# A change to a kernel

A Trainium2 kernel in raw Bass. Each change is traced through the code before it is run; then its result is given, and at the end why.

## The inputs

From the reference program:

~~~python
D_MODEL = 1024
BATCH = 1
SEQ = 512
DEPTH = 2
CHUNK = 64
Q_BLOCK = 128
N_MIXERS = 2
ATTN_HEADS = 8
ATTN_HEAD_DIM = 64
ATTN_WIDTH = ATTN_HEADS * 2 * ATTN_HEAD_DIM
ROPE_DIM = ATTN_HEAD_DIM // 4
ROPE_THETA = 500000.0
CONV_WIDTH = 3
CONV_CH = D_MODEL
D_FF = -(-8 * D_MODEL // (3 * 256)) * 256
ALPHA = (2 * DEPTH) ** 0.25
BETA = (8 * DEPTH) ** -0.25
N_ATTN_LAYERS = (DEPTH + 1) // 2
N_CONV_LAYERS = DEPTH // 2
LN_EPS = 1e-5
NEG_INF = -1e30
DEPTH_2 = 1
N_HEADS_ATTN = 8
N_KV_HEADS = 2
HEAD_DIM_ATTN = 64
ATTN_GROUP = N_HEADS_ATTN // N_KV_HEADS
WINDOW = 128
ATTN_BLOCK = WINDOW
N_REL_BUCKETS = 32
REL_MAX_DISTANCE = 128
N_HEADS_MLSTM = 4
HEAD_DIM_MLSTM = 128
MLSTM_CHUNK = 64
CONV_WIDTH_2 = 5
ATTN_Q_W = N_HEADS_ATTN * HEAD_DIM_ATTN
ATTN_KV_W = N_KV_HEADS * HEAD_DIM_ATTN
MLSTM_W = N_HEADS_MLSTM * HEAD_DIM_MLSTM
MLSTM_GATE_W = 2 * 2 * N_HEADS_MLSTM
MERGE_W = 2 * D_MODEL
D_IN_PROJ = sum(IN_SPLITS)
N_GROUPS = 4
EXPERTS_PER_GROUP = 8
TOP_K_EXPERT = 2
def setup_inputs(seed=0):
    out = dict(first_inputs(seed))
    for name, value in second_inputs(seed + 1).items():
        if name != "x":
            out[name + "_2"] = value
    return out
def setup_inputs(seed=0):
    import zlib
    import numpy as np
    out = dict(_drawn_inputs(seed))
    spreads = {}
    factors = {'attn_lambda_q2': 5.712,
     'attn_subln_g': 2.909,
     'norm1_g_2': 3.376,
     'attn_q_gain_2': 6.664,
     'attn_k_gain_2': 7.375,
     'attn_sink_2': 8.0,
     'mlstm_conv_b_2': 18.733,
     'mlstm_out_gain_2': 4.933,
     'merge_b_2': 7.072,
     'norm2_g_2': 2.704,
     'b_router_group_2': 3.343,
     'b_router_expert_2': 3.149}
    for name, (base, spread) in spreads.items():
        noise = np.random.default_rng([zlib.crc32(name.encode()), seed]).standard_normal(out[name].shape)
        drawn = base * np.exp(spread * noise) if base else spread * noise
        out[name] = __import__('jax').numpy.asarray(drawn.astype(out[name].dtype))
    for name, factor in factors.items():
        out[name] = (out[name] * factor).astype(out[name].dtype)
    return out
~~~

## The kernel

This version passes the check below. Parts that the changes do not touch are left out, as marked.

~~~python
import math
from contextlib import ExitStack, contextmanager
import numpy as np
import concourse.bass as bass
from concourse import mybir
F32 = mybir.dt.float32
F32R = mybir.dt.float32r
I32 = mybir.dt.int32
U32 = mybir.dt.uint32
ALU = mybir.AluOpType
ACT = mybir.ActivationFunctionType
AX_X = mybir.AxisListType.X
P = 128
SEQ = 512
TILES = SEQ // P
D = 1024
DC = D // P
BANKF = 512
HEADS = 8
DH = 64
# ... lines 21 to 30 left out
DH2 = 64
KVH = 2
GROUP = HEADS // KVH
NREL = 2 * P + 2 * P
BUCKETS = 32
MH = 4
TAPS = 5
PADT = TAPS // 2
QW, KVW, MW = 512, 128, 512
# ... lines 40 to 49 left out
HALFB = P // 2
MORE = 16
UNITS = EXPERTS + MORE
PAIRS = UNITS // 2
SLOTS = 12
ROUND = 8388608.0
# ... lines 56 to 61 stand in the diff
    def add(self, k=1):
        self.n += k
        return self.now
    @property
    def now(self):
        return self.start + self.n
    def mod(self, m):
        return (self.first + self.n) % m
@contextmanager
def turns(eng, n, per):
    if isinstance(n, int) and n < 1:
        return
    first = {c: c.now for c in per}
    with eng.Fori(0, n) as i:
# ... lines 76 to 78 left out
        for c, k in per.items():
            assert c.n == k, (c.sem, c.n, k)
    for c, k in per.items():
        c.start, c.n, c.first = first[c] + n * k, 0, first[c] + n * k
def groups(eng, n, per, body):
    if n >= 2:
        with turns(eng, n // 2, {c: 2 * k for c, k in per.items()}) as i:
            body(i * 2)
            body(i * 2 + 1)
    if n % 2:
        body(n - 1)
def build(nc, A, out):
    ctx = ExitStack()
    with ctx:
        base = (nc.sbuf_base + 63) // 64 * 64
        at = [base]
        def place(name, shape, dt, where=at):
            size = int(np.prod(shape[1:])) * 4
            t = nc.alloc_sbuf_tensor_at(name, shape, dt, offset=where[0])
            where[0] += (size + 31) // 32 * 32
            return t
        def sem(name):
            return ctx.enter_context(nc.semaphore(name))
        wraw = place("wraw", [P, RING, 2, BANKF], F32)
        whi = place("whi", [P, RING, 2, BANKF], F32R)
        wlo = place("wlo", [P, RING, 2, BANKF], F32R)
        xhi = place("xhi", [P, DC, SEQ], F32R)
        xlo = place("xlo", [P, DC, SEQ], F32R)
# ... lines 107 to 109 left out
        ident = place("ident", [P, P], F32)
# ... lines 111 to 113 left out
        nmax = place("nmax", [P, 2, 2], F32)
        lsum = place("lsum", [P, 2, 2], F32)
        rsum = place("rsum", [P, 2, 2], F32)
# ... lines 117 to 142 left out
        ad = [arena]
        q2T = place("q2T", [P, HEADS // 2, SEQ], F32, ad)
        k2T = place("k2T", [P, KVH, SEQ], F32, ad)
        v2 = place("v2", [P, TILES, KVW], F32, ad)
        qkm = place("qkm", [P, 2 * MH, SEQ], F32, ad)
        vm = place("vm", [P, TILES * MH, P + 1], F32, ad)
# ... lines 149 to 154 stand in the diff
        ds2 = place("ds2", [P, 64], F32, ad)
        vecs = place("vecs", [P, 96], F32, ad)
        at2 = [ad[0]]
        relb = place("relb", [P, HEADS, 3 * P], F32, at2)
        am = [ad[0]]
        wt = place("wt", [P, 2, SEQ], F32, am)
        hacc = place("hacc", [P, TILES, MH, P], F32, am)
        ag = [tail]
        qn = place("qn", [P, TILES, BANKF], F32, ag)
        sq2 = place("sq2", [P, TILES, BANKF], F32, ag)
        ag = [tail]
        gwraw = place("gwraw", [P, DC, 16], F32, [tail + 16384])
        gwhi = place("gwhi", [P, DC, 4, 32], F32R, [tail + 16384 + 512])
        gwlo = place("gwlo", [P, DC, 4, 32], F32R, [tail + 16384 + 512 + 4096])
# ... lines 169 to 176 stand in the diff
        assert au[0] <= tail
        ar = [ad[0]]
        rwraw = place("rwraw", [P, DC, ROUTE], F32, ar)
        rwhi = place("rwhi", [P, DC, ROUTE], F32R, ar)
        rwlo = place("rwlo", [P, DC, ROUTE], F32R, ar)
# ... lines 182 to 221 left out
        before = gb[:, 1, 384:512]
# ... lines 223 to 228 left out
        relrows = nc.dram_tensor("relrows", [HEADS, P * NREL], F32, kind="Internal").ap()
        y2d = nc.dram_tensor("y2d", [TOP * SEQ, D], F32, kind="Internal").ap()
        x2d = nc.dram_tensor("x2d", [SEQ, D], F32, kind="Internal").ap()
        ps = ctx.enter_context(nc.psum_tensor("ps", [P, 8, BANKF], F32))
# ... lines 233 to 235 left out
        w_used = sem("w_used")
        acc_free = sem("acc_free")
# ... lines 238 to 240 left out
        xn_ready = sem("xn_ready")
# ... lines 242 to 276 left out
        rel_stored = sem("rel_stored")
        relb_in = sem("relb_in")
# ... lines 279 to 281 left out
        gw_split = sem("gw_split")
        n2_ms = sem("n2_ms")
        n2_sd = sem("n2_sd")
        n2_done = sem("n2_done")
        n2_turned = sem("n2_turned")
        gate_full = sem("gate_full")
        gate_arg = sem("gate_arg")
# ... lines 289 to 294 stand in the diff
        c2_full = sem("c2_full")
        c2_max = sem("c2_max")
        c2_exp = sem("c2_exp")
        c2_prob = sem("c2_prob")
        c2_turned = sem("c2_turned")
        c2_keptT = sem("c2_keptT")
        c2_out = sem("c2_out")
        ya_hi = sem("ya_hi")
        ya_lo = sem("ya_lo")
        cols_full = sem("cols_full")
        cols_kept = sem("cols_kept")
# ... lines 306 to 310 left out
        sw_ready = sem("sw_ready")
        num_full = sem("num_full")
        num_kept = sem("num_kept")
# ... lines 314 to 350 left out
        def sc2(k, w):
            return scr[:, 0, (k % 2) * 512:(k % 2) * 512 + w]
        def pT2(k, w):
            return scr[:, 1, (k % 2) * 512:(k % 2) * 512 + w]
# ... lines 355 to 361 left out
        def _(sp):
            pair = [0]
            loads = [Count(w_loaded[s]) for s in range(RING)]
            hi, lo = Count(w_hi), Count(w_lo)
# ... lines 366 to 376 left out
            def moe_loads(sp):
                wx = A["l_expert"]
                sp.wait_ge(w_used, pair[0])
                def load_experts(ea, eb, i=None):
                    for s in range(SLOTS):
                        if i is not None:
                            sp.wait_ge(m_used, i * SLOTS + (s + 1))
                        src = wx[bass.ds(eb if s % 2 else ea, 1), s // 2, :, :].rearrange("e p n -> p (e n)")
                        sp.dma_start(wexp[s][:, :], src).then_inc(m_loaded[s], 16)
                load_experts(0, 1)
                for t in range(TILES):
                    sp.wait_ge(xn_ready, 16 + t + 1)
                    sp.dma_start(x2d[t * P:(t + 1) * P, :], scr[:, t % 2, :]).then_inc(x2_stored[t % 2], 16)
                sp.wait_ge(routed, 1)
# ... lines 391 to 395 left out
                sp.wait_ge(y_stored, more * 16 + 32)
                for t in range(TILES):
                    for k in range(TOP):
                        sp.dma_start(wexp[2 * t + k][:, 0:D], y2d[k * SEQ + t * P:k * SEQ + (t + 1) * P, :]).then_inc(y_in[t], 16)
                for t in range(TILES):
                    sp.wait_ge(xn_ready, 20 + t + 1)
                    sp.dma_start(out[0, t * P:(t + 1) * P, :], hres[:, t, :]).then_inc(out_done, 16)
                sp.wait_ge(out_done, 16 * TILES)
# ... lines 404 to 411 left out
            def looped(n, parts):
                j0 = pair[0]
                with sp.Fori(0, n) as g:
                    for u in range(RING):
                        s = (j0 + u) % RING
                        sp.wait_ge(w_hi, g * RING + (j0 + u - RING + 1))
                        sp.wait_ge(w_lo, g * RING + (j0 + u - RING + 1))
                        for dst, src in parts(g, u, s):
                            sp.dma_start(dst, src).then_inc(w_loaded[s], 16)
                pair[0] += n * RING
            def ffn_stream(layer):
# ... lines 423 to 426 left out
                looped(FC // 2, lambda g, u, s: [(wraw[:, s, :, part * H:(part + 1) * H], w[:, 2 * u:2 * u + 2, bass.ds(g * H, H)])
                                                 for part, w in enumerate((wg, wu))])
                rows_stream(wd, FC)
            ffn_stream(0)
            wc = A["conv_w_in"][0].rearrange("(k p) (three n) -> p k three n", p=P, three=3)
            looped(DC, lambda g, u, s: [(wraw[:, s, :, part * P:(part + 1) * P], wc[:, 2 * u:2 * u + 2, part, bass.ds(g * P, P)])
                                        for part in range(3)])
            rows_stream(A["conv_w_out"][0].rearrange("(k p) n -> p k n", p=P), DC)
            ffn_stream(1)
            w2 = A["w_in_2"][0].rearrange("(k p) n -> p k n", p=P)
            def block_stream(w, c0, cols, chunks=DC):
# ... lines 438 to 443 stand in the diff
            block_stream(w2, COL_VM, MW)
            block_stream(w2, COL_OM, MW)
            looped(4, lambda g, u, s: [(wraw[:, s, :, :], w2[:, 2 * u:2 * u + 2, bass.ds(g * BANKF + COL_MG, BANKF)])])
            wba = A["w_branch_attn_2"][0].rearrange("(k p) n -> p k n", p=P)
            wbm = A["w_branch_mlstm_2"][0].rearrange("(k p) n -> p k n", p=P)
            for half in range(2):
                block_stream(wba, half * BANKF, BANKF, 4)
                block_stream(wbm, half * BANKF, BANKF, 4)
# ... lines 452 to 455 left out
        def _(act):
            loads = [Count(w_loaded[s]) for s in range(RING)]
            hi, step = Count(w_hi), Count(act_step)
            used = Count(w_used)
            xthi = Count(xt_hi)
            sd = Count(sd_ready)
            def split(cols=BANKF, dmas=1, slot=None):
                s = hi.mod(RING)
                act.wait_ge(w_loaded[s], loads[s].add(16 * dmas))
                if hi.first + hi.n >= RING:
                    act.wait_ge(w_used, hi.now - (RING - 1))
                act.copy(whi[:, s, :, 0:cols], wraw[:, s, :, 0:cols]).then_inc(w_hi, 1)
                hi.add()
            def xt_split(t):
                act.wait_ge(xt_full, xthi.now + 1)
# ... lines 471 to 473 left out
            def roots(t):
                t_ = t
                act.wait_ge(ms_ready, sd.now + 1)
# ... lines 477 to 519 left out
            for k in range(U1 + 4):
                if k < U1:
# ... lines 522 to 526 left out
                    for c in range(2):
                        act.activation(prob[:, u % 2, c, 0:nk], ps[:, 2 * (u % 2) + c, 0:nk], ACT.Exp,
                                       bias=nmax[:, u % 2, c:c + 1],
# ... lines 530 to 562 left out
            def product_groups(n, dmas, cols, take, keep, next_split):
                per = {c: RING for c in (hi, used)} | {c: 1 for c in (free, kh, side)}
                per |= {c: 16 * dmas for c in loads}
                def body(g, following):
# ... lines 567 to 569 left out
                    act.wait_ge(acc_free, free.now)
                    par = free.mod(2)
                    take(par).then_inc(side_ready, 1)
                    side.add()
                    act.wait_ge(acc_free, free.add())
# ... lines 575 to 608 left out
            act.dma_start(vecs[:, :], A["l_vecs"]).then_inc(vec_in, 16)
            act.dma_start(cut[:, :, :], A["c_cut"]).then_inc(vec_in, 16)
            n2s = Count(n2_sd)
            def root2(cols):
                act.wait_ge(n2_ms, n2s.now + 1)
                act.activation(ds2[:, 0:cols], ds2[:, 0:cols], ACT.Sqrt).then_inc(n2_sd, 1)
                n2s.add()
            for _ in range(RING):
                split(cols=2 * KVW)
            root2(32)
# ... lines 619 to 666 stand in the diff
                    act.activation(sc2(k, w), sc2(k, w), ACT.Exp, bias=nmax[:, 0, k % 2:k % 2 + 1],
# ... lines 668 to 685 stand in the diff
                h, d = divmod(u, 2)
                act.wait_ge(mrow_full, u + 1)
                for si in range(TILES):
                    n = u * TILES + si
                    t0, t1 = ((si + 1) * P, SEQ) if d == 0 else (0, si * P)
                    if n >= 2:
                        act.wait_ge(sw_ready, n - 1)
                    a = acol[:, si, 64 * d + h:64 * d + h + 1]
                    dia = slice(si * P, (si + 1) * P)
                    if t1 > t0:
                        act.activation(wt[:, n % 2, t0:t1], ps[:, 4, t0:t1], ACT.Exp, bias=a).then_inc(wt_part, 1)
                    act.activation(wt[:, n % 2, dia], ps[:, 5, dia], ACT.Exp, bias=a).then_inc(wt_ready, 1)
            act.wait_ge(hm_ms, 1)
            act.activation(ds2[:, 0:16], ds2[:, 0:16], ACT.Sqrt).then_inc(hm_sd, 1)
            act.wait_ge(hm_gain, 1)
            act.copy(xhi[:, 4:8, :], scr4).then_inc(ym_hi, 1)
            for half in range(2):
                for _ in range(RING):
                    split()
                act.wait_ge(u_sum, half + 1)
                act.copy(uhi[:, 4 * half:4 * half + 4, :], mgs[:, 4 * half:4 * half + 4, :]).then_inc(u_hi, 1)
# ... lines 707 to 716 left out
            def keep_tokens(n):
                act.wait_ge(xg_turned, n + 1)
                act.copy(mx[:, :, :].rearrange("p (b c) n -> p b (c n)", b=2), ps[:, 4:6, :]).then_inc(mx_ready, 1)
            def gate(n):
# ... lines 721 to 723 left out
                act.activation(gsil[:, :], ps[:, 0, :], ACT.Silu).then_inc(g_silu, 1)
# ... lines 725 to 731 left out
        def _(pool):
            lo = Count(w_lo)
            def split(cols=BANKF, slot=None):
                s = lo.mod(RING)
                pool.wait_ge(w_hi, lo.now + 1)
                pool.tensor_tensor(wlo[:, s, :, 0:cols], wraw[:, s, :, 0:cols],
                                   whi[:, s, :, 0:cols].bitcast(F32), ALU.subtract).then_inc(w_lo, 1)
                lo.add()
            def splits(n, cols=BANKF):
                with turns(pool, n // RING, {lo: RING}):
                    for _ in range(RING):
                        split(cols)
                for _ in range(n % RING):
                    split(cols)
# ... lines 746 to 749 left out
            splits(FC // 2 * 4 + FC)
            splits(4)
            pool.wait_ge(gw_in, 16)
            pool.wait_ge(xn_ready, 4 * 4)
            pool.memset(gwhi[:, :, :, :].bitcast(F32), 0.0).then_inc(pool_step, 1)
            pool.memset(gwlo[:, :, :, :].bitcast(F32), 0.0).then_inc(pool_step, 1)
            pool.wait_ge(pool_step, 2)
            g4 = gwraw[:, :, :].rearrange("p k (q h) -> p k q h", h=4)
            pool.tensor_copy(gwhi[:, :, :, 0:4], g4).then_inc(pool_step, 1)
# ... lines 759 to 771 stand in the diff
            pool.tensor_copy(rwhi[:, :, :], rwraw[:, :, :]).then_inc(pool_step, 1)
            pool.wait_ge(pool_step, 4)
            pool.tensor_tensor(rwlo[:, :, :], rwraw[:, :, :], rwhi[:, :, :].bitcast(F32), ALU.subtract).then_inc(rw_split, 1)
            pool.wait_ge(w_lo, lo.now)
            pool.wait_ge(w_used, lo.now)
# ... lines 777 to 786 left out
            steps = Count(idx_now)
            def column(m, n):
                if steps.n or not isinstance(n, int):
                    pool.wait_ge(idx_now, steps.now)
                pool.tensor_copy(nowi[:, m, 0:1], idx[:, m, bass.ds(n, 1)]).then_inc(idx_now, 1)
                pool.wait_ge(idx_now, steps.add())
                pool.tensor_tensor(mark[:, :], ident[:, 0:1], ident[:, 0:1], ALU.mult).then_inc(idx_now, 1)
# ... lines 794 to 813 left out
        def _(dve):
            step = Count(dve_step)
            used, free, tfull = Count(w_used), Count(acc_free), Count(tile_full)
            ms, xn, xtlo = Count(ms_ready), Count(xn_ready), Count(xt_lo)
            gbs = Count(gb_in)
            def run(ins, count=step):
                ins.then_inc(count.sem, 1)
                dve.wait_ge(count.sem, count.add())
# ... lines 822 to 951 left out
            def product_groups(n, make, low):
                def body(g):
                    par = free.mod(2)
# ... lines 955 to 974 left out
            def gated(g, par):
                run(dve.tensor_tensor(upad[:, 2:2 + SEQ], scr[:, 0, 0:SEQ], ps[:, 4 * par + 1, :], ALU.mult))
                y = scr[:, 0, SEQ:2 * SEQ]
                tap = lambda k: cw[:, k, bass.ds(g, 1)]
# ... lines 979 to 990 left out
            def rms_tile(t, gain, base):
# ... lines 992 to 996 left out
                dve.wait_ge(sd_ready, ms.now)
# ... lines 998 to 1007 left out
            def head_norm(v, s, n, cols):
                run(dve.tensor_tensor(s, v, v, ALU.mult))
                run(dve.tensor_reduce(ds2[:, 0:n], s, AX_X, ALU.add))
                run(dve.tensor_scalar(ds2[:, 0:n], ds2[:, 0:n], 1.0 / DH2, RMS_EPS, ALU.mult, ALU.add), n2m)
                dve.wait_ge(n2_sd, n2m.now)
# ... lines 1013 to 1048 stand in the diff
                run(dve.scalar_tensor_tensor(R_(3, i), R_(0, f), 0.0, R_(2, f), ALU.min, ALU.subtract))
                run(dve.tensor_tensor_scan(rev(R_(4, i)), rev(R_(3, i)), rev(R_(5, i)), 0.0, ALU.add, ALU.add))
                run(dve.tensor_tensor(arow[i, :], R_(0, i), R_(4, i), ALU.subtract))
# ... lines 1052 to 1113 stand in the diff
                h, d = divmod(u, 2)
                if d == 0:
                    dve.wait_ge(st_full, h + 1)
                for si in range(TILES):
                    n = u * TILES + si
                    t0, t1 = (si * P, SEQ) if d == 0 else (0, (si + 1) * P)
# ... lines 1120 to 1160 left out
            for half in range(2):
                ga_, gm_ = mgs[:, 4 * half:4 * half + 4, :], mgs[:, 8 + 4 * half:12 + 4 * half, :]
                for g in (ga_, gm_):
                    par = free.mod(2)
# ... lines 1165 to 1298 left out
        def _(pe):
# ... lines 1300 to 1302 left out
            def pair_ready(ahead=0):
                pe.wait_ge(w_lo, pair.now + 1 + ahead)
            def three(dst, ahi, alo, bhi, blo, start, stop):
                pe.matmul(dst, ahi, bhi, start=start, stop=False)
                pe.matmul(dst, ahi, blo, start=False, stop=False)
                return pe.matmul(dst, alo, bhi, start=False, stop=stop)
# ... lines 1309 to 1326 left out
            def feature_group(banks, chunks=DC, first=0):
                par = free.mod(2)
                if free.first + free.n >= 2:
                    pe.wait_ge(acc_free, free.now - 1)
                for u in range(chunks // 2):
                    pair_ready()
                    s = pair.mod(RING)
                    for c in range(2):
                        k = 2 * u + c
                        for b in range(banks):
                            f = slice(b * P, (b + 1) * P)
                            mm = three(ps[:, 4 * par + b, :], whi[:, s, c, f], wlo[:, s, c, f],
                                       xhi[:, first + k, :], xlo[:, first + k, :], k == 0, k == chunks - 1)
                    mm.then_inc(w_used, 1)
                    pair.add()
                free.add()
# ... lines 1343 to 1353 left out
            def row_sums(ahi, alo, chunks):
                steps = [(k, half) for k in range(0, chunks, 2) for half in range(2)]
                body, last = steps[:-RING], steps[-RING:]
                for n, (k0, half) in enumerate(body):
                    pair_ready()
                    s = pair.mod(RING)
                    for c in range(2):
                        for t in range(TILES):
                            tok = slice(t * P, (t + 1) * P)
# ... lines 1363 to 1366 left out
                for t in range(TILES):
                    tok = slice(t * P, (t + 1) * P)
# ... lines 1369 to 1406 left out
            def scores(u):
# ... lines 1408 to 1411 left out
                for c in range(2):
                    part = slice(c * DH, (c + 1) * DH)
# ... lines 1414 to 1440 left out
            pe.wait_ge(o_kept, U1)
# ... lines 1442 to 1451 left out
            pe.wait_ge(acc_free, free.now)
# ... lines 1453 to 1456 left out
            ffn(normed)
            def token_cols(cols):
                if free.first + free.n >= 2:
                    pe.wait_ge(acc_free, free.now - 1)
                token_group(cols)
# ... lines 1462 to 1530 stand in the diff
                if d == 0:
                    if u:
                        pe.wait_ge(sw_ready, u * TILES)
                    for si in range(TILES):
                        mm = pe.matmul(ps[:, si, :], qkm[:, MH + h, si * P:(si + 1) * P], qkm[:, h, :], start=True, stop=True)
# ... lines 1536 to 1546 left out
                pe.wait_ge(sw_ready, (u + 1) * TILES)
                if u:
                    pe.wait_ge(num_kept, u)
                for t in range(TILES):
                    ss = range(t + 1) if d == 0 else range(t, TILES)
                    for si in ss:
                        mm = pe.matmul(ps[:, 6 + t // 2, (t % 2) * 129:(t % 2) * 129 + 129], scr4[:, si, t * P:(t + 1) * P],
                                       vm[:, si * MH + h, :], start=(si == ss[0]), stop=(si == ss[-1]))
                mm.then_inc(num_full, 1)
            pe.wait_ge(hm_done, 1)
            for h in range(MH):
# ... lines 1558 to 1563 stand in the diff
                    feature_group(4, 4, 4 * branch)
            pe.wait_ge(acc_free, free.now)
            pe.wait_ge(u_lo, 2)
            row_sums(uhi, ulo, DC)
            turn_normed(normed)
            pe.wait_ge(rw_split, 1)
            for t in range(TILES):
                tok = slice(t * P, (t + 1) * P)
# ... lines 1572 to 1597 left out
            def hidden(n):
# ... lines 1599 to 1601 left out
                for quad in range(2):
                    for bank in range(2):
                        s = 4 * quad + 2 * bank
                        for half in range(2):
                            pe.wait_ge(m_loaded[s + half], n * 16 + 16)
# ... lines 1607 to 1638 left out
V_QG, V_KG, V_GATE = 0, 1, 2
V_SINK = 3
V_CONVB = 11
V_OG = 19
V_MERGE = 23
V_CONV = 39
def buckets():
    rel = np.arange(NREL) - (2 * P - 1)
    half, exact = BUCKETS // 2, BUCKETS // 4
# ... lines 1648 to 1674 left out
        np.repeat(a.astype(np.float32).reshape(TILES, P, 1, HALF), 8, axis=2).transpose(1, 0, 2, 3))
# ... lines 1676 to 1683 left out
def layout(v):
# ... lines 1685 to 1688 left out
    vec[:, V_QG] = np.tile(v["attn_q_gain_2"][0], 2)
# ... lines 1690 to 1719 left out
~~~

## The check

Each version is built for the chip and then run in the instruction-level simulator with its race detector on. The run must end, and the outputs must be finite and agree with the reference within bounds. A version can fail by a data race, a semaphore race, a deadlock, NaN or inf, wrong values, a read of memory that it has not written, or a refusal by the build. The simulator fills memory that was never written with NaN and refuses most reads of bytes that still belong to an earlier tile. The race detector takes semaphore waits and drains, with what follows from them, as order. Queue order serves between TensorE's matmuls and transposes, except in the row-tile case below; on another engine it does not order a compute instruction's write after an earlier compute instruction's read, whatever the distance. It also counts as data races, when nothing orders them, two engines on one PSUM bank and 32-partition quadrant, reads included; two matmuls from different row tiles of one tiling mode into one bank and quadrant; and two Pool instructions in which different Q7 cores both read or both write the same 16 partitions, the cores being counted from each operand's start partition. A wait on an engine's compute instruction covers its earlier compute instructions. Most reads of SBUF or PSUM bytes last written under another tensor's name are refused, padding included.

## Change 1, to the kernel above

~~~diff
--- before.py
+++ after.py
@@ -56,6 +56,19 @@
 HUGE = 3e38
 RING = 4
 U1 = TILES * HEADS
+PARTS = (5, 4, 5, 4, 5, 4, 5)
+KM, VM, OM, MG = 0, 1, 2, 3
+def schedule():
+    steps = []
+    for g, n in enumerate(PARTS):
+        counts = (2, 2, 1, 2, 1) if n == 5 else (2, 2, 2, 2)
+        u = 0
+        for c in counts:
+            steps.append([(g, (u + i) // 2, (u + i) % 2) for i in range(c)])
+            u += c
+    return steps
+STEPS = schedule()
+ENDED = {sum(PARTS[:g + 1]): g for g in range(len(PARTS))}
 class Count:
     def __init__(self, sem):
         self.sem, self.start, self.n, self.first = sem, 0, 0, 0
@@ -149,6 +162,7 @@
         som = place("som", [P, TILES, MW], F32, ad)
         tail = ad[0]
         mgs = place("mgs", [P, 2 * DC, SEQ], F32, ad)
+        ad[0] += 128
         negM = place("negM", [P, SEQ], F32, ad)
         acol = place("acol", [P, TILES, 68], F32, ad)
         enm = place("enm", [P, TILES, 68], F32, ad)
@@ -169,8 +183,8 @@
         rows = place("rows", [P, 6, SEQ], F32, [tail])
         nmrow = place("nmrow", [P, SEQ], F32, [tail + 12288])
         arow = place("arow", [P, SEQ], F32, [tail + 14336])
-        cpad = place("cpad", [P, MH, SEQ + 2 * PADT], F32, [tail])
-        cacc = place("cacc", [P, 2, SEQ], F32, [tail + 16384 + 9216])
+        cpad = [place(f"cpad{m}", [P, MH, SEQ + 2 * PADT], F32, [tail + 16384 + m * 8256]) for m in range(2)]
+        assert tail + 16384 + 2 * 8256 <= tail + 32768 + 128
         au = [arena]
         uhi = place("uhi", [P, DC, SEQ], F32R, au)
         ulo = place("ulo", [P, DC, SEQ], F32R, au)
@@ -289,6 +303,10 @@
         gate_exp = sem("gate_exp")
         gate_ln = sem("gate_ln")
         gate_rows = sem("gate_rows")
+        q2_kept = sem("q2_kept")
+        qm_kept = sem("qm_kept")
+        bank_free = sem("bank_free")
+        ya_kept = sem("ya_kept")
         conv_done = sem("conv_done")
         conv_silu = sem("conv_silu")
         vm_kept = sem("vm_kept")
@@ -438,6 +456,11 @@
                 for k in range(0, chunks, 2):
                     load(lambda s: [(wraw[:, s, :, 0:cols], w[:, k:k + 2, c0:c0 + cols])])
             block_stream(w2, COL_Q, QW)
+            sp.wait_ge(rel_stored, 16)
+            sp.wait_ge(xn_ready, 16)
+            for h in range(HEADS):
+                src = relrows[h, P - 1:P - 1 + P * (NREL - 1)].rearrange("(q c) -> q c", c=NREL - 1)[:, 0:3 * P]
+                sp.dma_start(relb[:, h, :], src).then_inc(relb_in, 16)
             block_stream(w2, COL_K, 2 * KVW)
             block_stream(w2, COL_QM, MW)
             block_stream(w2, COL_QM + MW, MW)
@@ -619,48 +642,44 @@
             for _ in range(RING):
                 split()
             root2(8)
+            for _ in range(RING - 1):
+                split()
             for d in range(2):
                 f = slice(64 * d + 32, 64 * d + 36)
                 act.wait_ge(gate_arg, d + 1)
                 act.activation(rows[f, 1, :], rows[f, 1, :], ACT.Exp).then_inc(gate_exp, 1)
+            for d in range(2):
+                f = slice(64 * d + 32, 64 * d + 36)
                 act.wait_ge(gate_exp, d + 1)
                 act.activation(rows[f, 2, :], rows[f, 1, :], ACT.Ln, bias=1.0).then_inc(gate_ln, 1)
             act.wait_ge(vec_in, 32)
-            for m in range(2):
-                for _ in range(RING):
-                    split()
-                for c in range(MH):
-                    n = m * MH + c
-                    act.wait_ge(conv_done, n + 1)
-                    act.activation(qkm[:, n, :], cacc[:, n % 2, :], ACT.Silu, bias=vecs[:, V_CONVB + n:V_CONVB + n + 1]).then_inc(conv_silu, 1)
-            for _ in range(RING):
-                split()
-            for _ in range(RING):
-                split()
-            used.add(4 * 6)
-            free.add(6)
-            act.wait_ge(w_used, used.now)
-            par = free.mod(2)
-            act.wait_ge(acc_free, free.now)
-            act.activation(som[:, :, :], ps[:, 4 * par:4 * par + 4, :], ACT.Sigmoid).then_inc(acc_free, 1)
-            free.add()
-            def merge_gates(g, following):
-                for _ in range(RING):
-                    following()
-                act.wait_ge(w_used, used.add(RING))
-                par = free.mod(2)
+            used.add(4 * 3)
+            first = used.now
+            left = [4 * len(PARTS) - (RING - 1)]
+            def side_kept(g):
+                act.wait_ge(w_used, first + 4 * (g + 1))
                 for b in range(4):
-                    ins = act.activation(mgs[:, bass.ds(g * 4 + b, 1), :].rearrange("p c n -> p (c n)"), ps[:, 4 * par + b, :],
-                                         ACT.Sigmoid, bias=vecs[:, bass.ds(g * 4 + (V_MERGE + b), 1)])
-                ins.then_inc(acc_free, 1)
-                free.add()
-            groups(act, 3, {hi: RING, used: RING, free: 1} | {c: 16 for c in loads}, lambda g: merge_gates(g, lambda: split()))
-            merge_gates(3, lambda: split())
-            for k in range(4 * HEADS + 2):
-                if k < 4 * HEADS:
+                    if g == OM:
+                        ins = act.activation(som[:, b, :], ps[:, 4 + b, :], ACT.Sigmoid)
+                    else:
+                        n = 4 * (g - MG) + b
+                        ins = act.activation(mgs[:, n, :], ps[:, 4 + b, :], ACT.Sigmoid, bias=vecs[:, V_MERGE + n:V_MERGE + n + 1])
+                    ins.then_inc(bank_free, 1)
+            def keep_probs(j):
+                n, h = divmod(j, HEADS)
+                w = (min(n + 2, TILES) - max(n - 1, 0)) * P
+                act.wait_ge(c2_turned, j + 1)
+                if j >= 2:
+                    act.wait_ge(c2_out, j - 1)
+                act.copy(pT2(j, w), ps[:, 2, 0:w]).then_inc(c2_keptT, 1)
+            for k in range(U1 + 2):
+                if ENDED.get(k, VM) >= OM:
+                    side_kept(ENDED[k])
+                if 1 <= k <= U1:
+                    keep_probs(k - 1)
+                if k < U1:
                     n, h = divmod(k, HEADS)
-                    lo_, hi_ = max(n - 1, 0), min(n + 2, TILES)
-                    w = (hi_ - lo_) * P
+                    w = (min(n + 2, TILES) - max(n - 1, 0)) * P
                     act.wait_ge(c2_max, k + 1)
                     if k >= 2:
                         act.wait_ge(c2_prob, k - 1)
@@ -668,18 +687,19 @@
                                    accum_out=lsum[:, 0, k % 2:k % 2 + 1]).then_inc(c2_exp, 1)
                     act.activation(lsum[:, 1, k % 2:k % 2 + 1], vecs[:, V_SINK + h:V_SINK + h + 1], ACT.Exp,
                                    bias=nmax[:, 0, k % 2:k % 2 + 1]).then_inc(c2_exp, 1)
-                if 1 <= k <= 4 * HEADS:
-                    j = k - 1
-                    n, h = divmod(j, HEADS)
-                    w = (min(n + 2, TILES) - max(n - 1, 0)) * P
-                    act.wait_ge(c2_turned, j + 1)
-                    if j >= 2:
-                        act.wait_ge(c2_out, j - 1)
-                    act.copy(pT2(j, w), ps[:, 2 + j % 2, 0:w]).then_inc(c2_keptT, 1)
+                    for _ in range(1 if k == 0 else sum(c for _, _, c in STEPS[k - 1])):
+                        if left[0]:
+                            left[0] -= 1
+                            split()
+                if 10 <= k < 14:
+                    for n in range(2 * (k - 10), 2 * (k - 10) + 2):
+                        act.wait_ge(conv_done, n + 1)
+                        act.activation(qkm[:, n, :], qkm[:, n, :], ACT.Silu, bias=vecs[:, V_CONVB + n:V_CONVB + n + 1]).then_inc(conv_silu, 1)
                 if k >= 2 and k % HEADS == 1:
-                        n = (k - 2) // HEADS
-                        act.wait_ge(c2_out, k - 1)
-                        act.copy(xhi[:, 0:4, n * P:(n + 1) * P], ps[:, 4 + n % 2, :].rearrange("p (c n) -> p c n", n=P)).then_inc(ya_hi, 1)
+                    n = (k - 2) // HEADS
+                    act.wait_ge(c2_out, k - 1)
+                    act.copy(q2T[:, :, n * P:(n + 1) * P], ps[:, 3, :].rearrange("p (c n) -> p c n", n=P)).then_inc(ya_kept, 1)
+            used.add(4 * len(PARTS))
             act.wait_ge(cols_kept, 2)
             act.activation(enm[:, :, :], enm[:, :, :], ACT.Exp).then_inc(enm_ready, 1)
             for u in range(2 * MH):
@@ -759,13 +779,13 @@
             pool.wait_ge(pool_step, 3)
             pool.tensor_tensor(gwlo[:, :, :, 0:4], g4, gwhi[:, :, :, 0:4].bitcast(F32), ALU.subtract).then_inc(gw_split, 1)
             splits(4, 2 * KVW)
-            splits(4 * 4)
-            splits(4 * 4)
-            pool.wait_ge(rel_stored, 16)
+            splits(4 * 8)
+            pool.wait_ge(w_used, lo.now)
+            pool.wait_ge(ya_kept, TILES)
+            pool.tensor_copy(xhi[:, 0:4, :], q2T[:, :, :]).then_inc(ya_hi, 1)
+            pool.wait_ge(ya_hi, 1)
+            pool.tensor_tensor(xlo[:, 0:4, :], q2T[:, :, :], xhi[:, 0:4, :].bitcast(F32), ALU.subtract).then_inc(ya_lo, 1)
             splits(4)
-            for h in range(HEADS):
-                src = relrows[h, P - 1:P - 1 + P * (NREL - 1)].rearrange("(q c) -> q c", c=NREL - 1)[:, 0:3 * P]
-                pool.dma_start(relb[:, h, :], src).then_inc(relb_in, 16)
             splits(4)
             splits(8)
             pool.wait_ge(route_in, 48)
@@ -1013,36 +1033,41 @@
                 run(dve.reciprocal(ds2[:, 0:n], ds2[:, 0:n]))
                 return ds2[:, 0:n].unsqueeze(2).to_broadcast([P, n, DH2])
             dve.wait_ge(w_used, used.add(4))
-            run(dve.tensor_copy(qn[:, :, :], ps[:, 0:4, :]))
+            run(dve.tensor_copy(qn[:, :, :], ps[:, 0:4, :]), free)
             q3 = qn[:, :, :].rearrange("p t (h e) -> p (t h) e", e=DH2)
             s3 = sq2[:, :, :].rearrange("p t (h e) -> p (t h) e", e=DH2)
             b3 = head_norm(q3, s3, 32, QW)
             run(dve.tensor_tensor(q3, q3, b3, ALU.mult), n2d)
-            dve.wait_ge(n2_turned, 1)
-            run(dve.tensor_scalar(q2T[:, :, :], ps[:, 0:4, :], vecs[:, V_QG:V_QG + 1], DH2 ** -0.5, ALU.mult, ALU.mult), free)
             dve.wait_ge(w_used, used.add(4))
             k3 = sq2[:, 0, :].rearrange("p (t e) -> p t e", e=KVW)
-            run(dve.tensor_copy(v2[:, :, :], ps[:, 4:8, KVW:2 * KVW]))
             run(dve.tensor_copy(k3, ps[:, 4:8, 0:KVW]))
+            run(dve.tensor_copy(v2[:, :, :], ps[:, 4:8, KVW:2 * KVW]), free)
             kh3 = sq2[:, 0, :].rearrange("p (g e) -> p g e", e=DH2)
             b3 = head_norm(kh3, sq2[:, 1, :].rearrange("p (g e) -> p g e", e=DH2), 8, KVW)
-            kd = qn[:, :, :].rearrange("p a b -> p (a b)")[:, 0:4 * 256].rearrange("p (g c e) -> p g c e", c=2, e=DH2)
+            kd = sq2[:, 2:4, :].rearrange("p a b -> p (a b)").rearrange("p (g c e) -> p g c e", c=2, e=DH2)
             run(dve.tensor_tensor(kd[:, :, 0, :], kh3, b3, ALU.mult))
             run(dve.tensor_tensor(kd[:, :, 1, :], kh3, b3, ALU.mult), n2d)
+            qk_ = Count(q2_kept)
+            dve.wait_ge(n2_turned, 1)
+            run(dve.tensor_scalar(q2T[:, :, :], ps[:, 4:8, :], vecs[:, V_QG:V_QG + 1], DH2 ** -0.5, ALU.mult, ALU.mult), qk_)
             dve.wait_ge(n2_turned, 2)
-            run(dve.tensor_scalar(k2T[:, :, :], ps[:, 4:6, :], vecs[:, V_KG:V_KG + 1], None, ALU.mult), free)
+            run(dve.tensor_scalar(k2T[:, :, :], ps[:, 4:6, :], vecs[:, V_KG:V_KG + 1], None, ALU.mult), qk_)
             dve.wait_ge(gate_full, 1)
             ga, gr = Count(gate_arg), Count(gate_rows)
             R_ = lambda n, sl: rows[sl, n, :]
-            run(dve.tensor_scalar(rows[:, 0, :], ps[:, 0, :], vecs[:, V_GATE:V_GATE + 1], None, ALU.add), free)
+            run(dve.tensor_scalar(rows[:, 0, :], ps[:, 6, :], vecs[:, V_GATE:V_GATE + 1], None, ALU.add), qk_)
+            for d in range(2):
+                f = slice(64 * d + 32, 64 * d + 36)
+                run(dve.scalar_tensor_tensor(R_(1, f), R_(0, f), -1.0, R_(0, f), ALU.mult, ALU.min), ga)
             run(dve.memset(rows[:, 5, :], 0.0))
             run(dve.memset(arow[:, :], 0.0))
             run(dve.memset(nmrow[:, :], 0.0))
             run(dve.memset(negM[:, :], 0.0))
-            for d in range(2):
-                f = slice(64 * d + 32, 64 * d + 36)
-                run(dve.scalar_tensor_tensor(R_(1, f), R_(0, f), -1.0, R_(0, f), ALU.mult, ALU.min), ga)
-            for d in range(2):
+            for m in range(2):
+                run(dve.memset(cpad[m][:, :, 0:PADT], 0.0))
+                run(dve.memset(cpad[m][:, :, PADT + SEQ:2 * PADT + SEQ], 0.0))
+            run(dve.memset(vm[:, :, P:P + 1], 1.0))
+            def gate_scan(d):
                 f, i = slice(64 * d + 32, 64 * d + 36), slice(64 * d, 64 * d + 4)
                 rev = (lambda a: a) if d == 0 else (lambda a: a[:, ::-1])
                 dve.wait_ge(gate_ln, d + 1)
@@ -1052,62 +1077,53 @@
                 run(dve.tensor_tensor_scan(rev(R_(3, i)), rev(arow[i, :]), rev(arow[i, :]), 0.0, ALU.max, ALU.max))
                 run(dve.tensor_scalar(negM[i, :], R_(3, i), -1.0, None, ALU.mult))
                 run(dve.tensor_tensor(nmrow[i, :], negM[i, :], R_(4, i), ALU.subtract), gr)
-            ck = Count(cols_kept)
-            dve.wait_ge(cols_full, 1)
-            run(dve.tensor_copy(acol[:, :, :], ps[:, 0, 0:4 * 68].rearrange("p (t c) -> p t c", c=68)), ck)
-            run(dve.tensor_copy(enm[:, :, :], ps[:, 1, 0:4 * 68].rearrange("p (t c) -> p t c", c=68)), ck)
-            cv = Count(conv_done)
-            run(dve.memset(cpad[:, :, 0:PADT], 0.0))
-            run(dve.memset(cpad[:, :, PADT + SEQ:2 * PADT + SEQ], 0.0))
-            for m in range(2):
-                par = free.mod(2)
-                dve.wait_ge(w_used, used.add(4))
-                run(dve.tensor_copy(cpad[:, :, PADT:PADT + SEQ], ps[:, 4 * par:4 * par + 4, :]), free)
-                for c in range(MH):
-                    n = m * MH + c
-                    y = cacc[:, n % 2, :]
-                    tap = lambda k: vecs[:, V_CONV + n * TAPS + k:V_CONV + n * TAPS + k + 1]
-                    if n >= 2:
-                        dve.wait_ge(conv_silu, n - 1)
-                    run(dve.tensor_scalar(y, cpad[:, c, 0:SEQ], tap(0), None, ALU.mult))
-                    for k in range(1, TAPS):
-                        run(dve.scalar_tensor_tensor(y, cpad[:, c, k:k + SEQ], tap(k), y, ALU.mult, ALU.add), cv if k == TAPS - 1 else step)
-            run(dve.memset(vm[:, :, P:P + 1], 1.0))
-            par = free.mod(2)
+            ck, cv, bf, qmk = Count(cols_kept), Count(conv_done), Count(bank_free), Count(qm_kept)
+            def conv(n):
+                m, c = divmod(n, MH)
+                y = qkm[:, n, :]
+                tap = lambda k: vecs[:, V_CONV + n * TAPS + k:V_CONV + n * TAPS + k + 1]
+                run(dve.tensor_scalar(y, cpad[m][:, c, 0:SEQ], tap(0), None, ALU.mult))
+                for k in range(1, TAPS):
+                    run(dve.scalar_tensor_tensor(y, cpad[m][:, c, k:k + SEQ], tap(k), y, ALU.mult, ALU.add), cv if k == TAPS - 1 else step)
             dve.wait_ge(w_used, used.add(4))
-            run(dve.tensor_copy(vm[:, :, 0:P], ps[:, 4 * par:4 * par + 4, :].rearrange("p t (h e) -> p (t h) e", e=P)), free)
-            used.add(4 + 16)
-            free.add(1 + 4)
+            for b in range(MH):
+                run(dve.tensor_copy(cpad[0][:, b, PADT:PADT + SEQ], ps[:, b, :]), qmk)
+            first = used.now
             mx2, pr2 = Count(c2_max), Count(c2_prob)
-            yl = Count(ya_lo)
             dve.wait_ge(relb_in, 16 * HEADS)
-            for k in range(4 * HEADS + 2):
-                if k < 4 * HEADS:
-                    n, h = divmod(k, HEADS)
-                    lo_, hi_ = max(n - 1, 0), min(n + 2, TILES)
-                    w = (hi_ - lo_) * P
-                    j0 = (lo_ - n + 1) * P
-                    dve.wait_ge(c2_full, k + 1)
-                    if k >= 2:
-                        dve.wait_ge(c2_turned, k - 1)
-                    run(dve.tensor_tensor_reduce(sc2(k, w), ps[:, k % 2, 0:w], relb[:, h, j0:j0 + w], 1.0,
-                                                 vecs[:, V_SINK + h:V_SINK + h + 1], ALU.add, ALU.max, ds2[:, 32 + k % 2:33 + k % 2]))
-                    run(dve.tensor_scalar(nmax[:, 0, k % 2:k % 2 + 1], ds2[:, 32 + k % 2:33 + k % 2], -1.0, None, ALU.mult), mx2)
-                if 1 <= k <= 4 * HEADS:
-                    j = k - 1
-                    n, h = divmod(j, HEADS)
-                    w = (min(n + 2, TILES) - max(n - 1, 0)) * P
-                    dve.wait_ge(c2_exp, 2 * j + 2)
-                    q = slice(j % 2, j % 2 + 1)
-                    run(dve.tensor_tensor(rsum[:, 0, q], lsum[:, 0, q], lsum[:, 1, q], ALU.add))
-                    run(dve.reciprocal(rsum[:, 1, q], rsum[:, 0, q]))
-                    run(dve.tensor_scalar(sc2(j, w), sc2(j, w), rsum[:, 1, q], None, ALU.mult), pr2)
-                if k >= 2 and k % HEADS == 1:
-                        n = (k - 2) // HEADS
-                        dve.wait_ge(ya_hi, n + 1)
-                        tok = slice(n * P, (n + 1) * P)
-                        run(dve.tensor_tensor(xlo[:, 0:4, tok], ps[:, 4 + n % 2, :].rearrange("p (c n) -> p c n", n=P),
-                                              xhi[:, 0:4, tok].bitcast(F32), ALU.subtract), yl)
+            for k in range(U1):
+                n, h = divmod(k, HEADS)
+                lo_, hi_ = max(n - 1, 0), min(n + 2, TILES)
+                w = (hi_ - lo_) * P
+                j0 = (lo_ - n + 1) * P
+                q = slice(k % 2, k % 2 + 1)
+                if ENDED.get(k) == KM:
+                    dve.wait_ge(w_used, first + 4)
+                    for b in range(MH):
+                        run(dve.tensor_copy(cpad[1][:, b, PADT:PADT + SEQ], ps[:, 4 + b, :]), bf)
+                if ENDED.get(k) == VM:
+                    dve.wait_ge(w_used, first + 8)
+                    for b in range(TILES):
+                        run(dve.tensor_copy(vm[:, MH * b:MH * (b + 1), 0:P], ps[:, 4 + b, :].rearrange("p (h e) -> p h e", e=P)), bf)
+                    dve.wait_ge(cols_full, 1)
+                    run(dve.tensor_copy(acol[:, :, :], ps[:, 4, 0:4 * 68].rearrange("p (t c) -> p t c", c=68)), ck)
+                    run(dve.tensor_copy(enm[:, :, :], ps[:, 5, 0:4 * 68].rearrange("p (t c) -> p t c", c=68)), ck)
+                dve.wait_ge(c2_full, k + 1)
+                if k >= 2:
+                    dve.wait_ge(c2_turned, k - 1)
+                run(dve.tensor_tensor_reduce(sc2(k, w), ps[:, k % 2, 0:w], relb[:, h, j0:j0 + w], 1.0,
+                                             vecs[:, V_SINK + h:V_SINK + h + 1], ALU.add, ALU.max, ds2[:, 32 + k % 2:33 + k % 2]))
+                run(dve.tensor_scalar(nmax[:, 0, q], ds2[:, 32 + k % 2:33 + k % 2], -1.0, None, ALU.mult), mx2)
+                if k < 2:
+                    gate_scan(k)
+                elif k < 10:
+                    conv(k - 2)
+                dve.wait_ge(c2_exp, 2 * k + 2)
+                run(dve.tensor_tensor(rsum[:, 0, q], lsum[:, 0, q], lsum[:, 1, q], ALU.add))
+                run(dve.reciprocal(rsum[:, 1, q], rsum[:, 0, q]))
+                run(dve.tensor_scalar(sc2(k, w), sc2(k, w), rsum[:, 1, q], None, ALU.mult), pr2)
+            used.add(4 * len(PARTS))
+            swc, nk_ = Count(sw_ready), Count(num_kept)
             swc, nk_ = Count(sw_ready), Count(num_kept)
             parts = 0
             for u in range(2 * MH):
@@ -1462,69 +1478,99 @@
                 free.add()
             token_cols(QW)
             token_cols(2 * KVW)
+            def part(g, u, c, banks, token=False):
+                if c == 0:
+                    pair_ready()
+                s, k = pair.mod(RING), 2 * u + c
+                for b in range(4):
+                    if g is not None and k == 0:
+                        if g > 0:
+                            pe.wait_ge(bank_free, 4 * (g - 1) + b + 1)
+                        if g == OM and b < 2:
+                            pe.wait_ge(cols_kept, b + 1)
+                    f = slice(b * P, (b + 1) * P)
+                    if token:
+                        mm = three(ps[:, banks + b, :], xhi[:, k, f], xlo[:, k, f], whi[:, s, c, :], wlo[:, s, c, :], k == 0, k == DC - 1)
+                    else:
+                        mm = three(ps[:, banks + b, :], whi[:, s, c, f], wlo[:, s, c, f], xhi[:, k, :], xlo[:, k, :], k == 0, k == DC - 1)
+                if c == 1:
+                    mm.then_inc(w_used, 1)
+                    pair.add()
+            pe.wait_ge(acc_free, free.now - 1)
+            for u in range(2):
+                part(None, u, 0, 0)
+                part(None, u, 1, 0)
+            pe.wait_ge(acc_free, free.now)
             pe.wait_ge(n2_done, 1)
             for c in range(4):
                 for t in range(TILES):
-                    mm = pe.transpose(ps[:, c, t * P:(t + 1) * P], qn[:, t, c * P:(c + 1) * P], ident[:, :])
+                    mm = pe.transpose(ps[:, 4 + c, t * P:(t + 1) * P], qn[:, t, c * P:(c + 1) * P], ident[:, :])
             mm.then_inc(n2_turned, 1)
-            pe.wait_ge(gw_split, 1)
-            pe.wait_ge(acc_free, free.now - 1)
-            for k in range(DC):
-                mm = three(ps[:, 0, :], gwhi[:, k, :, :].rearrange("p q h -> p (q h)"), gwlo[:, k, :, :].rearrange("p q h -> p (q h)"),
-                           xhi[:, k, :], xlo[:, k, :], k == 0, k == DC - 1)
-            mm.then_inc(gate_full, 1)
-            free.add()
-            kd = qn[:, :, :].rearrange("p a b -> p (a b)")
+            part(None, 2, 0, 0)
+            part(None, 2, 1, 0)
+            kd = sq2[:, 2:4, :].rearrange("p a b -> p (a b)")
             pe.wait_ge(n2_done, 2)
+            pe.wait_ge(q2_kept, 1)
             for v in range(KVH):
                 for t in range(TILES):
                     mm = pe.transpose(ps[:, 4 + v, t * P:(t + 1) * P], kd[:, (t * KVH + v) * P:(t * KVH + v + 1) * P], ident[:, :])
             mm.then_inc(n2_turned, 1)
-            pe.wait_ge(acc_free, free.now)
-            pe.wait_ge(gate_rows, 2)
-            for n, src in enumerate((arow, nmrow)):
-                for t in range(TILES):
-                    mm = pe.transpose(ps[:, n, t * 68:(t + 1) * 68], src[0:68, t * P:(t + 1) * P], ident[0:68, 0:68])
-            mm.then_inc(cols_full, 1)
-            pe.wait_ge(cols_kept, 2)
-            feature_group(4)
-            feature_group(4)
-            token_cols(MW)
-            token_cols(MW)
-            groups(pe, 4, {pair: RING, free: 1}, lambda g: feature_group(4))
-            pe.wait_ge(acc_free, free.now)
-            for k in range(4 * HEADS + 2):
-                if k < 4 * HEADS:
+            pe.wait_ge(gw_split, 1)
+            for k in range(DC):
+                mm = three(ps[:, 6, :], gwhi[:, k, :, :].rearrange("p q h -> p (q h)"), gwlo[:, k, :, :].rearrange("p q h -> p (q h)"),
+                           xhi[:, k, :], xlo[:, k, :], k == 0, k == DC - 1)
+            mm.then_inc(gate_full, 1)
+            part(None, 3, 0, 0)
+            part(None, 3, 1, 0)
+            pe.wait_ge(q2_kept, 3)
+            for k in range(U1 + 2):
+                if k < U1:
                     n, h = divmod(k, HEADS)
                     lo_, hi_ = max(n - 1, 0), min(n + 2, TILES)
-                    part = slice((h % 2) * DH2, (h % 2 + 1) * DH2)
+                    half = slice((h % 2) * DH2, (h % 2 + 1) * DH2)
                     if k >= 2:
                         pe.wait_ge(c2_max, k - 1)
-                    pe.matmul(ps[:, k % 2, 0:(hi_ - lo_) * P], q2T[part, h // 2, n * P:(n + 1) * P],
-                              k2T[part, h // GROUP, lo_ * P:hi_ * P], start=True, stop=True).then_inc(c2_full, 1)
-                if 1 <= k <= 4 * HEADS:
+                    else:
+                        pe.wait_ge(qm_kept, k + 1)
+                    pe.matmul(ps[:, k % 2, 0:(hi_ - lo_) * P], q2T[half, h // 2, n * P:(n + 1) * P],
+                              k2T[half, h // GROUP, lo_ * P:hi_ * P], start=True, stop=True).then_inc(c2_full, 1)
+                if 1 <= k <= U1:
                     j = k - 1
                     n, h = divmod(j, HEADS)
                     lo_, hi_ = max(n - 1, 0), min(n + 2, TILES)
                     pe.wait_ge(c2_prob, j + 1)
-                    if j >= 2:
-                        pe.wait_ge(c2_keptT, j - 1)
+                    if j >= 1:
+                        pe.wait_ge(c2_keptT, j)
+                    else:
+                        pe.wait_ge(qm_kept, MH)
                     for m in range(hi_ - lo_):
-                        mm = pe.transpose(ps[:, 2 + j % 2, m * P:(m + 1) * P], sc2(j, (m + 1) * P)[:, m * P:(m + 1) * P], ident[:, :])
+                        mm = pe.transpose(ps[:, 2, m * P:(m + 1) * P], sc2(j, (m + 1) * P)[:, m * P:(m + 1) * P], ident[:, :])
                     mm.then_inc(c2_turned, 1)
                 if k >= 2:
                     j = k - 2
                     n, h = divmod(j, HEADS)
                     lo_, hi_ = max(n - 1, 0), min(n + 2, TILES)
                     pe.wait_ge(c2_keptT, j + 1)
-                    if h == 0 and n >= 2:
-                        pe.wait_ge(ya_lo, n - 1)
+                    if h == 0 and n >= 1:
+                        pe.wait_ge(ya_kept, n)
                     for m in range(hi_ - lo_):
-                        mm = pe.matmul(ps[(h % 2) * DH2:(h % 2 + 1) * DH2, 4 + n % 2, (h // 2) * P:(h // 2 + 1) * P],
+                        mm = pe.matmul(ps[(h % 2) * DH2:(h % 2 + 1) * DH2, 3, (h // 2) * P:(h // 2 + 1) * P],
                                        v2[:, lo_ + m, (h // GROUP) * DH2:(h // GROUP + 1) * DH2],
                                        pT2(j, (m + 1) * P)[:, m * P:(m + 1) * P], start=(m == 0), stop=(lo_ + m == hi_ - 1))
                     mm.then_inc(c2_out, 1)
-            pe.wait_ge(ya_lo, TILES)
+                if ENDED.get(k) == VM:
+                    pe.wait_ge(gate_rows, 2)
+                    for n, src in enumerate((arow, nmrow)):
+                        pe.wait_ge(bank_free, 4 * VM + n + 1)
+                        for t in range(TILES):
+                            mm = pe.transpose(ps[:, 4 + n, t * 68:(t + 1) * 68], src[0:68, t * P:(t + 1) * P], ident[0:68, 0:68])
+                    mm.then_inc(cols_full, 1)
+                if k < U1:
+                    for g, u, c in STEPS[k]:
+                        part(g, u, c, 4, token=g in (VM, OM))
+            pe.wait_ge(ya_kept, TILES)
+            pe.wait_ge(bank_free, 4 * len(PARTS))
+            pe.wait_ge(conv_silu, 2 * MH)
             pe.wait_ge(conv_silu, 2 * MH)
             for u in range(2 * MH):
                 h, d = divmod(u, 2)
@@ -1558,6 +1604,7 @@
                 for t in range(TILES):
                     mm = pe.transpose(ps[:, h, t * P:(t + 1) * P], hacc[:, t, h, :], ident[:, :])
             mm.then_inc(hm_turned, 1)
+            pe.wait_ge(ya_lo, 1)
             pe.wait_ge(ym_lo, 1)
             for half in range(2):
                 for branch in range(2):
~~~

### Trace

1. Hunks in order.
   - `PARTS`, `STEPS` and `ENDED` define an interleaving schedule.
   - 128 bytes are added after `mgs`. `cpad` becomes two tensors and `cacc` goes.
   - New semaphores: `q2_kept`, `qm_kept`, `bank_free`, `ya_kept`.
   - SP takes over the `relb` DMAs.
   - ACT: splits, conv silu and `som`/`mgs` sigmoids move inside the attention loop, and its copy of the outputs there now writes `q2T`.
   - Pool: `splits(4 * 8)`, then it makes `xhi`/`xlo[:, 0:4]` from `q2T`.
   - DVE: `kd` moves to `sq2[:, 2:4]`; q transposes are read from banks 4-7; gate scans and conv go inside the loop.
   - PE: `part`, with QM in banks 0-3, side groups in 4-7, scores in 0-1, turned in 2 and out in 3.

2. Schedule. `PARTS` sums to 32 = `U1`. Counts (2,2,1,2,1) and (2,2,2,2) both give 8 halves, so 4 pairs per group. `ENDED` keys are 5, 9, 14, 18, 23, 27, 32. ACT's loop runs to k=33, so key 32 (g=6) is reached, and `n = 4 * (g - MG) + b` spans 0..15.

3. Space. `rows` is tail+0..12288, `nmrow` ends at 14336 and `arow` at 16384. One `cpad` is 4*516*4 = 8256 bytes, so the pair spans 16384..32896, exactly tail+32768+128, where `negM` starts. `gwhi` and `gwlo` span 16896..25088, beneath both `cpad`s. Can the `cpad` memsets hit them while PE reads? They follow `dve.wait_ge(gate_full, 1)`, attached to the last gate matmul, so no. `arow`/`nmrow` cover the new `kd` (12288..16384). PE reads `kd` before the gate matmuls, so the same wait covers that.

4. `kd` size: 8*2*64 = 1024 floats, the two rows of `sq2`. `kh3` is row 0 and the scratch is row 1, so nothing collides. `qn` is left alone until `rows[:, 0, :]` is written, after both `n2_turned` values.

5. PE preamble. QM u=0,1 into banks 0-3 waits `free.now - 1`, the `qn` copy. The q transposes into 4-7 wait `free.now`. That is incremented by the `v2` copy, which comes after the completed `k3` copy, so both reads are over. The k transposes wait `q2_kept` 1. The gate goes to bank 6, which `q2T`'s read had released. `pe.wait_ge(q2_kept, 3)` precedes the first KM part.

6. Can the ring deadlock here? ACT's three early KM splits need QM u0, u1, u2 used. PE reaches u2 after the q transposes, which need `n2_done` 1, and ACT's `root2(32)` is issued earlier. `root2(8)` needs DVE's k work only. QM u3 follows the gate, whose `gw_split` Pool issues before its KV splits. Then ACT handles `gate_arg`. No cycle.

7. Splits in the loop. At k=0 one split completes KM's four, needing QM u3 used. At k=1, pair 5 needs KM u0 used, done in PE's step 0. By the end of ACT's iteration k-1, 4 plus the pairs of steps 0..k-2 are split, until `left` is used up at 28. PE step k needs at most two pairs beyond those steps. Total: 3 + 25 = 28. Pool's 32 equals QM plus seven groups.

8. Loop, k=0: scores into bank 0 wait `qm_kept` 1, and k=1 waits 2. The transpose of j=0 into bank 2 waits `qm_kept` 4, which also covers bank 3. Middle, k=9:
   - PE scores wait `c2_max` 8, transposes of j=8 wait `c2_prob` 9 and `c2_keptT` 8, and out of j=7 gives `c2_out` 8.
   - PE then waits `bank_free` 5 and 6 and turns `arow`/`nmrow` into banks 4 and 5.
   - DVE's iteration 9 has first raised `bank_free` to 8 and waits `cols_full`. PE needs nothing later from DVE before that, so it advances.
   - OM's first parts wait `bank_free` 5..8 and `cols_kept` 1, 2.

9. Are the two incrementing engines on `bank_free` a semaphore race? DVE makes 1..8. ACT's first comes after `w_used` first+12, which PE reaches only after waiting for `bank_free` 8. The increments are ordered. k=14: ACT runs `side_kept` before `keep_probs(13)`. PE's iteration 14 needs `c2_keptT` 13, already given, and its step waits 9..12. The last wait is 28.

10. Bank 3 and `q2T`. At k=9, 17, 25, 33 ACT waits `c2_out` 8, 16, 24, 32 and writes the `q2T` columns of tile n. PE's scores of that tile precede that `c2_out` matmul. TensorE matmuls finish in order by the Trainium skill (TensorE page), so the reads are done. PE's first out of tile n+1 waits `ya_kept` n+1.

11. Other slots. `pT2(j)` is rewritten after `c2_out` j-1; `sc2(k)` after `c2_turned` k-1; `lsum` after `c2_prob` k-1. `nmax` is rewritten after DVE's own `c2_exp` wait. Bank 2 is reused after `c2_keptT` j.

12. Conv. DVE's conv(0..7) runs at k=2..9. `cpad[0]` is filled before the loop and `cpad[1]` at k=5, before conv(4) at k=6. ACT's in-place silu waits `conv_done` n+1, and PE waits `conv_silu` 8 before reading `qkm`. All `cpad` bytes read were written under its own names.

13. `mgs` over `rows`, `arow` and `cpad`. Rows 0-3 are written at k=18 and 4-7 at k=23, after the k=9 transposes. Rows 8-15 come at k=27 and 32, after conv. ACT has waited on later `c2_max` values, and DVE's run() waits complete its conv reads.

14. Pool's `xhi` write waits `w_used` at all pairs and `ya_kept` 4. `xlo` waits `ya_hi`. PE gains `pe.wait_ge(ya_lo, 1)` before the branch groups. ACT's `uhi` over `q2T` comes after `u_sum` 1, beyond the first half's branch groups. Operands are all SBUF, legal for Pool.

15. Counts. DVE and PE each add 2 to `free` where both added 11. The parity turns even on both, so the merge groups start in banks 0-3. Those banks last held the hm transposes, and `ym_lo` gates the rewrite. `used` on DVE is 12+28 = 40, and ACT has the same. ACT's own `free` adds disappear; no printed later ACT line uses it, and lines 707-716 are left out.

16. `relb` on SP waits `rel_stored` 16 and `xn_ready` 16, and DVE waits 128, all eight full increments. The issuer of the relrows store is left out. The printed lines show no need for later weights. `wt` and `hacc` reuse those bytes after the loop.

17. After the loop PE writes banks 0-3 and 4-7. `c2_prob` 32, `c2_keptT` 32, `ya_kept` 4 and `bank_free` 28 cover them. The doubled `swc, nk_` and `conv_silu` lines are harmless.

18. No printed line fails. The riskiest new access is the side groups in banks 4-7 with a shared `bank_free`, closed by `pe.wait_ge(bank_free, 4 * (g - 1) + b + 1)`. Remaining doubt lies in the unseen `rel_stored` producer and ACT's later counts. The forecast is a pass.

Verdict before the run: it passes the check (chance of passing: 82 in 100).

### Result

The version deadlocked.

~~~text
DeadlockException: Deadlock detected!
simulate(): machine quiescent with 52 timeline(s) still parked — deadlock:
  core 0 I-11078: parked on SemWait { wait: SyncWait { sync_type: semaphore, id: 105, ant_name: Some("w_lo"), wait_mode: sem_ge_imm, wait_value: Some(257), wait_reg: None }, receive_overhead_ns: 29 }
  core 0 I-11097: 
~~~

## Trying a fix

The message, cut after its second entry, shows a wait for `w_lo` 257. Only PE's `pair_ready` plausibly fits: the printed streams make 260 pairs in all, if the left-out first attention layer has 32, so 257 is the fifth pair of `row_sums(uhi, ulo, DC)`. Pool's 257th split waits for `w_hi` 257. ACT is four splits short. After the QM ring the old code split KM, VM, OM and MG0, then four more rings in `merge_gates`: 32 splits, the last ring being the first branch half. `left = [4 * len(PARTS) - (RING - 1)]` gives 3 + 25 = 28, and the half loop and tail are unchanged, so ACT ends at 256. Step 7 compared 28 with seven groups and missed the lookahead ring. A repair has to split four more pairs; after the loop all side pairs get used without further ACT work.

~~~diff
--- before.py
+++ after.py
@@ -701,4 +701,6 @@
                     act.copy(q2T[:, :, n * P:(n + 1) * P], ps[:, 3, :].rearrange("p (c n) -> p c n", n=P)).then_inc(ya_kept, 1)
             used.add(4 * len(PARTS))
+            for _ in range(RING):
+                split()
             act.wait_ge(cols_kept, 2)
             act.activation(enm[:, :, :], enm[:, :, :], ACT.Exp).then_inc(enm_ready, 1)
~~~

ACT again makes 32 splits after the QM ring, so the half loop and the tail split the pairs they split before the change, and `w_hi` can reach 260. The new four wait for the last MG pairs used, which PE's step 31 gives before `c2_out` 32, already awaited by ACT. SP and Pool need nothing later from ACT. The remaining risk is a race or a wrong value in later code that the deadlock hid, including left-out lines using ACT's `free`. Chance of passing: 84 in 100.

The patched version passed the check.

The run confirms that four more ACT splits end the deadlock, and that no other fault caught by this check was hidden behind it; the patched version was not run on a chip. The patch cures the fault and adds no wait beyond those inside `split()`. It issues these four splits after the attention loop, where the failed version did not issue them at all. The 32 pairs for the first attention layer, and with them the reading of 257, were a guess at left-out lines; the shortfall of four splits rests on the diff alone.

## Why change 1 failed

A wait for at least a count needs that many increments from somewhere, and Pool's `pool.wait_ge(w_hi, lo.now + 1)` takes one ACT split for each of its own. Before the change the two totals agreed because `merge_gates(3, lambda: split())` split the ring of the next phase through `following()`. The Trainium skill's page on debugging hangs lists unsatisfiable semaphore waits among the usual causes, so a chip would hang too (not run).

The trace in hindsight. The forecast was wrong. Step 7 counted "Total: 3 + 25 = 28" and "Pool's 32 equals QM plus seven groups", and stopped at those groups. It never set ACT's 28 added splits beside the 32 that the change removed, while Pool's own sum stayed the same: 16 + 16 + 4 + 4 + 8 before and 32 + 4 + 4 + 8 after.

Step 15 compared `free` and `used` across engines but did not carry ACT's `hi` to the end of the kernel. Step 6 asked about a ring deadlock only in the preamble. Step 18's "No printed line fails" was false, since the removed and added ACT splits are all printed. It put the remaining doubt in the `rel_stored` producer and in ACT's later counts in general, without making this comparison.

To carry over. When a change rewrites a loop that runs one group ahead in a shared ring, total the producer's steps removed and added, including the look-ahead group for the next phase, and compare them with the unchanged totals on the other engines.
